# A change to a kernel

A Trainium2 kernel in Tile. Each change is traced through the code before it is run; then its result is given, and at the end why.

## The inputs

From the reference program:

~~~python
D_MODEL = 1024
BATCH = 1
SEQ = 256
DEPTH = 2
GRID_W = 64
CTX_LEN = 256
N_MIXERS = 2
N_LRU_LAYERS = (DEPTH + N_MIXERS - 1) // N_MIXERS
N_ATTN_LAYERS = DEPTH // N_MIXERS
D_RNN = D_MODEL
N_LRU_BLOCKS = 8
LRU_BLOCK = D_RNN // N_LRU_BLOCKS
CONV_W = 4
LRU_C = 8.0
HEAD_DIM = 64
N_HEADS = D_MODEL // HEAD_DIM
N_KV_HEADS = 4
KV_GROUP = N_HEADS // N_KV_HEADS
ROPE_THETA = 10000.0
Q_BLOCK = 128
N_EXPERTS = 16
N_EXPERT_GROUPS = 4
EXPERTS_PER_GROUP = N_EXPERTS // N_EXPERT_GROUPS
TOP_K = 2
EXPERT_FF = 512
N_MOD = 6
EPS = 1e-6
kernel_name = "hybrid_rglru_gqa_grouped_moe_dit"
~~~

The reference program's inputs, by name, type and shape:

~~~text
x: float32 [1, 256, 1024]
c: float32 [1, 1024]
ctx: float32 [1, 256, 1024]
c_ctx: float32 [1024]
ada_w: float32 [2, 1024, 6144]
ada_b: float32 [2, 6144]
norm_mix_w: float32 [2, 1024]
norm_ffn_w: float32 [2, 1024]
lru_in_w: float32 [1, 1024, 2048]
lru_conv_w: float32 [1, 4, 1024]
lru_conv_b: float32 [1, 1024]
lru_gate_a_w: float32 [1, 2, 8, 128, 128]
lru_gate_a_b: float32 [1, 2, 1024]
lru_gate_x_w: float32 [1, 2, 8, 128, 128]
lru_gate_x_b: float32 [1, 2, 1024]
lru_lambda: float32 [1, 2, 1024]
lru_out_w: float32 [1, 1024, 1024]
attn_qkv_w: float32 [1, 1024, 1536]
attn_q_norm_w: float32 [1, 64]
attn_k_norm_w: float32 [1, 64]
attn_o_w: float32 [1, 1024, 1024]
router_w: float32 [1024, 16]
router_b: float32 [16]
moe_w1: float32 [2, 16, 1024, 512]
moe_w3: float32 [2, 16, 1024, 512]
moe_w2: float32 [2, 16, 512, 1024]
~~~

## The kernel

This version passes the check below. Parts that the changes do not touch are left out, as marked.

~~~python
import itertools
from contextlib import ExitStack
import concourse.bass as bass
import concourse.tile as tile
from concourse import mybir
from concourse._compat import with_exitstack
F32 = mybir.dt.float32
F32R = mybir.dt.float32r
BF16 = mybir.dt.bfloat16
I32 = mybir.dt.int32
AF = mybir.ActivationFunctionType
ALU = mybir.AluOpType
AX = mybir.AxisListType
ET = mybir.EngineType
D = 1024
NK = 8
E = 16
FF = 512
# ... lines 19 to 25 left out
NV = 5
# ... lines 27 to 30 left out
FIRST = 4
# ... lines 32 to 47 left out
def hybrid_kernel(ctx: ExitStack, tc: tile.TileContext, x, c, ctxt, c_ctx, ada_w, ada_b, norm_mix_w, norm_ffn_w,
# ... lines 49 to 53 left out
    cp = ctx.enter_context(tc.tile_pool(reuse_waits="tile", name="const", bufs=1))
    wp = ctx.enter_context(tc.tile_pool(reuse_waits="tile", name="weights", bufs=NW))
    banks = {}
    def open_banks(name):
        banks["ctx"] = ExitStack()
        banks["pool"] = banks["ctx"].enter_context(tc.tile_pool(reuse_waits="tile", name=name, bufs=8, space=PSUM))
    open_banks("psum0")
    dp = ctx.enter_context(tc.tile_pool(reuse_waits="tile", name="dram", bufs=1, space=bass.MemoryType.DRAM))
# ... lines 62 to 66 left out
        if dbg is not None and name in dbg:
            nc.gpsimd.dma_start(dbg[name], ap)
    jobs = []
    live = {}
    state = {"sent": 0, "held": 0}
    counts, wanted, issued = {}, {}, []
# ... lines 73 to 76 left out
    def send(pool=wp):
# ... lines 78 to 83 left out
        if key[0] in ("w1", "w2", "w3") and key[2] >= FIRST:
            i, k = key[1:]
            if (i, k) not in wanted:
                cnk, eok = counts[i]
                wanted[i, k] = (nc.values_load(cnk[0:1, k:k + 1], engines=[ET.SP], min_val=0, max_val=512),
                                nc.values_load(eok[0:1, k:k + 1], engines=[ET.SP], min_val=0, max_val=E - 1))
# ... lines 90 to 109 left out
        live[key] = t, pool
# ... lines 111 to 116 left out
    def mm3(pb, wh, wl, xh, xl, start, stop):
        nc.tensor.matmul(pb, wh, xh, start=start, stop=False, skip_group_check=True)
        nc.tensor.matmul(pb, wh, xl, start=False, stop=False, skip_group_check=True)
        nc.tensor.matmul(pb, wl, xh, start=False, stop=stop, skip_group_check=True)
# ... lines 121 to 137 left out
    def moe_jobs(i):
        for e in range(E):
            for name, w, d in (("w1", moe_w1, 0), ("w3", moe_w3, 0), ("w2", moe_w2, 1)):
                for k in [e - d] + ([e] if d and e == E - 1 else []):
                    if 0 <= k < FIRST:
                        add_job((name, i, k), [(0, 4096, w[i, k].rearrange("(k p) f -> p k f", p=128))])
                    elif k >= FIRST:
# ... lines 145 to 159 left out
    ip = init.enter_context(tc.tile_pool(reuse_waits="tile", name="init", bufs=1, side="right"))
# ... lines 161 to 217 left out
        for dst, at in ((lt_b, C_LT), (io_b, C_IO), (dup_b, C_DUP)):
# ... lines 219 to 221 left out
    adx = ctx.enter_context(tc.tile_pool(reuse_waits="tile", name="adx", bufs=2))
# ... lines 223 to 303 left out
    def biases(i, conds):
        B, nj = vec(i, SH_F), len(conds)
        pr = bank()
        for z, j in enumerate(conds):
            for k in range(NK):
                nc.tensor.matmul(pr[:, z * E:(z + 1) * E], B[:, k, j:j + 1].to_broadcast([128, 128]), rw[:, k, :],
                                 start=k == 0, stop=k == NK - 1)
        nc.vector.tensor_add(rbb[:, 0:nj, :], pr[:, 0:nj * E].rearrange("p (j e) -> p j e", j=nj),
                             rb.unsqueeze(1).to_broadcast([128, nj, E]))
    class Router:
        def __init__(self, i, chunks, pool):
            self.i, self.chunks, self.pool = i, chunks, pool
            C = len(chunks)
# ... lines 317 to 399 left out
        def logits(self, n):
# ... lines 401 to 404 left out
            nc.vector.scalar_tensor_tensor(self.lg[:, n, :], pl[:, 0:E], self.ss[n], rbb[:, self.conds.index(j), :], ALU.mult, ALU.add)
    def project_out(R, src, key, fill=()):
        C = len(R.chunks)
# ... lines 408 to 452 left out
    with tc.tile_pool(reuse_waits="tile", name="big0", bufs=1) as bp:
        hctx = ExitStack()
        hctx.enter_context(tc.manual_schedule(engines={ET.Pool}))
        hp = hctx.enter_context(tc.tile_pool(reuse_waits="tile", name="h0", bufs=1))
# ... lines 457 to 478 left out
        with tc.tile_pool(reuse_waits="tile", name="n0", bufs=2) as n0, \
                tc.manual_schedule(engines={ET.PE, ET.Activation, ET.DVE}):
# ... lines 481 to 495 left out
        with tc.tile_pool(reuse_waits="tile", name="m0", bufs=1) as mp:
# ... lines 497 to 527 left out
                        r[m, d] = t
                return r
            def back(b, uc, r, pg):
                e = {}
                for d in range(2):
                    col = d * 8 + b
                    e[d] = mp.tile([128, 512], F32, tag=f"e{d}", name=f"e{d}")
                    nc.scalar.activation(e[d], r[0, d], AF.Exp, scale=k8n[:, col:col + 1])
                    nc.scalar.activation(r[0, d], r[0, d], AF.Tanh, scale=k4[:, col:col + 1])
                gl = mp.tile([128, 512], F32, tag="gl", name="gl")
                nc.scalar.activation(gl, pg, AF.Gelu_apprx_tanh)
                for d in range(2):
                    nc.scalar.activation(r[0, d], r[0, d], AF.Sqrt)
                hs = {}
                for d in range(2):
                    nc.vector.tensor_mul(r[1, d], r[1, d], uc)
                    nc.vector.scalar_tensor_tensor(r[0, d], e[d], 1.0, r[0, d], ALU.add, ALU.mult)
                    nc.vector.tensor_mul(r[1, d], r[1, d], r[0, d])
                    h = r[0, d]
                    if d == 0:
                        nc.vector.tensor_tensor_scan(h, e[d], r[1, d], 0.0, ALU.mult, ALU.add)
                    else:
                        nc.vector.tensor_tensor_scan(h[:, 255::-1], e[d][:, 255::-1], r[1, d][:, 255::-1], 0.0,
                                                     ALU.mult, ALU.add)
                        nc.vector.tensor_tensor_scan(h[:, 511:255:-1], e[d][:, 511:255:-1], r[1, d][:, 511:255:-1],
                                                     h[:, 0:1], ALU.mult, ALU.add)
                    hs[d] = h
                nc.vector.tensor_add(hs[0], hs[0], hs[1])
                nc.vector.tensor_mul(yT[:, b, :], hs[0], gl)
            u = front(0)
            pg = product("ing", 0)
            split("in", 1)
            tables(mp)
            for b in range(8):
                r = gate_mm(b, *u[1:])
                if b < 7:
                    split("ing", b + 1)
                    split_gates(b + 1)
                nxt = front(b + 1) if b < 7 else None
                ras = [ada_mm(*t) for t in EARLY[b]]
                back(b, u[0], r, pg)
                if b < 7:
                    pg = product("ing", b + 1)
                for t, ra in zip(EARLY[b], ras):
                    ada_sum(*t, ra)
                if b < 6:
                    split("in", b + 2)
                if b == 5:
                    zero = mp.tile([128, 256], F32, name="zero")
                    nc.gpsimd.memset(zero, 0.0)
                    for a in range(4):
                        nc.gpsimd.dma_start(yr0[a * 128:(a + 1) * 128, :].rearrange("p (b f) -> p b f", b=4),
                                            zero.unsqueeze(1).to_broadcast([128, 4, 256]))
                u = nxt
            for _ in range(2):
                send()
        show("yT0", yT)
        hctx.close()
        with tc.tile_pool(reuse_waits="tile", name="o0", bufs=2) as op:
            R0 = Router(0, [0, 1, 2, 3], op)
            with tc.manual_schedule(engines={ET.PE}):
                R0.spreads()
                adas(*FILL[0])
                project_out(R0, yT, "out", FILL[1])
    show("xr0", xr)
    def moe(R, after=None):
        with ExitStack() as ctx2:
            ctx2.enter_context(tc.manual_schedule(engines={ET.PE}))
            moe_(R, ctx2.enter_context(tc.tile_pool(reuse_waits="tile", name=f"route{R.i}", bufs=1, side="right")),
                 after is not None)
        if after is not None:
            for k in (("w1", E - 2), ("w3", E - 2), ("w2", E - 2), ("w1", E - 1)):
                done((k[0], R.i, k[1]), False)
            after(R.yr)
    def moe_(R, rp, early):
        i, chunks, conds, hr, yr, lg = R.i, R.chunks, R.conds, R.hr, R.yr, R.lg
        C = len(chunks)
        T = 128 * C
        NX = 2
        xg = [rp.tile([128, D], F32, name=f"xg{a}") if i == 0 else xr[:, a, :] for a in range(NX)]
# ... lines 608 to 614 stand in the diff
            cg = cst[:, C_CG:C_CG + C * E].rearrange("p (c e) -> p c e", c=C)
            def small(shape, name, dt=F32):
                return q.tile(shape, dt, name=name, bufs=1)
            G4 = C * 4
            mx = small([128, C], "mx")
            nc.vector.tensor_reduce(mx, lg, AX.X, ALU.max)
            p = small([128, C, E], "p")
            nc.vector.tensor_sub(p, lg, mx.unsqueeze(2).to_broadcast([128, C, E]))
            nc.scalar.activation(p, p, AF.Exp)
            nc.vector.tensor_copy(V[:, :, :, 0], cst[:, C_P:C_P + 1].unsqueeze(2).to_broadcast([128, C, E]))
            nc.vector.tensor_copy(V[:, :, :, 1], cg)
            nc.vector.tensor_reduce(mx, p, AX.X, ALU.add)
            nc.vector.reciprocal(mx, mx)
            nc.vector.tensor_mul(p, p, mx.unsqueeze(2).to_broadcast([128, C, E]))
            show(f"p{i}", p)
            ltm = cst[:, C_LM:C_LM + 16]
            def ranks(v, n, name):
                v3 = v.rearrange("p (n i) -> p n i", i=4)
                vj = v3.unsqueeze(2).to_broadcast([128, n, 4, 4])
                vi = v3.unsqueeze(3).to_broadcast([128, n, 4, 4])
                gt = small([128, n, 4, 2, 4], name + "g")
                nc.vector.tensor_tensor(gt[:, :, :, 1, :], vj, vi, ALU.is_equal)
                nc.vector.tensor_tensor(gt[:, :, :, 0, :], vj, vi, ALU.is_gt)
                nc.vector.tensor_mul(gt[:, :, :, 1, :], gt[:, :, :, 1, :],
                                     ltm.rearrange("p (i j) -> p i j", i=4).unsqueeze(1).to_broadcast([128, n, 4, 4]))
                rk = small([128, n * 4], name + "r")
                nc.vector.tensor_reduce(rk, gt.rearrange("p n i t j -> p (n i) (t j)"), AX.X, ALU.add)
                return rk
            pf = p.rearrange("p c e -> p (c e)")
            rk = ranks(pf, G4, "k1")
            m = small([128, C * E], "m")
            nc.vector.tensor_scalar(m, rk, 1.5, None, ALU.is_lt)
            pm = rp.tile([128, C * E], F32, name="pm")
            nc.vector.tensor_mul(pm, pf, m)
            gs = small([128, G4], "gs")
            nc.vector.tensor_reduce(gs, pm.rearrange("p (n i) -> p n i", i=4), AX.X, ALU.add)
            gk = ranks(gs, C, "k2")
            nc.vector.tensor_scalar(gk, gk, 0.5, None, ALU.is_lt)
            mb = small([128, C * E], "mb", BF16)
            for t in (mb, m):
                nc.vector.tensor_mul(t.rearrange("p (n i) -> p n i", i=4), m.rearrange("p (n i) -> p n i", i=4),
                                     gk.unsqueeze(2).to_broadcast([128, G4, 4]))
            pp = bank()
            for n in range(C):
                nc.tensor.matmul(pp[:, n * E:(n + 1) * E], lt_b, mb[:, n * E:(n + 1) * E], start=True, stop=n == 0)
                for n2 in range(n):
                    nc.tensor.matmul(pp[:, n * E:(n + 1) * E], ones_b, mb[:, n2 * E:(n2 + 1) * E], start=False,
                                     stop=n2 == n - 1)
            pcn = bank()
            for n in range(C):
                nc.tensor.matmul(pcn[:, 0:E], ones_b, mb[:, n * E:(n + 1) * E], start=n == 0, stop=n == C - 1)
            cn = rp.tile([128, E], I32, name="cn")
            cnf = rp.tile([128, E], F32, name="cnf")
            ps1 = rp.tile([128, C * E], F32, name="ps1")
            nc.vector.tensor_mul(pm, pf, m)
            mx = rp.tile([128, C], F32, name="mx")
            nc.vector.tensor_reduce(mx, pm.rearrange("p (c e) -> p c e", c=C), AX.X, ALU.add)
            nc.vector.scalar_tensor_tensor(ps1, pp[:, 0:C * E], 1.0, m, ALU.add, ALU.mult)
            nc.vector.tensor_copy(cn, pcn[:, 0:E])
            nc.vector.tensor_copy(cnf, pcn[:, 0:E])
            show(f"cn{i}", cn)
            gate = rp.tile([128, C, E], F32, name="gate")
            def values(lo, hi, gv):
                for s in range(3):
                    nc.vector.tensor_copy(V[:, :, lo:hi, 2 + s], gv[:, :, lo:hi])
                    if s < 2:
                        nc.vector.tensor_sub(gv[:, :, lo:hi], gv[:, :, lo:hi], V[:, :, lo:hi, 2 + s])
            def gates():
                nc.vector.reciprocal(mx, mx)
                nc.vector.tensor_mul(gate, pm.rearrange("p (c e) -> p c e", c=C), mx.unsqueeze(2).to_broadcast([128, C, E]))
                values(0, FIRST, gate)
        ps1v = ps1.rearrange("p (c e) -> p c e", c=C)
        work = ExitStack()
        wk = work.enter_context(tc.tile_pool(reuse_waits="tile", name=f"moe{i}", bufs=2))
        banks["ctx"].close()
        mp = work.enter_context(tc.tile_pool(reuse_waits="tile", name=f"psm{i}", bufs=2, space=PSUM))
        def mbank(tag, bufs):
            return mp.tile([128, 512], F32, tag=tag, name=tag, bufs=bufs)
        class Lists:
            def __init__(self, e, b0, nb, pool, tag):
                self.e, self.b0, self.nb, self.pool, self.tag = e, b0, nb, pool, tag
            def match(self):
                self.ohs = []
                w = 128 * self.nb
                for n in range(C):
                    oh = wk.tile([128, w], BF16, tag=f"oh{self.tag}", name="oh", bufs=2 * C if self.tag == "m" else C)
                    at = (ps1v if self.e < FIRST else psp)[:, n, self.e:self.e + 1]
                    if self.b0 == 0:
                        nc.vector.tensor_scalar(oh[:, 0:w], io_b[:, 0:w], at, None, ALU.is_equal)
                    else:
                        nc.vector.tensor_scalar(oh[:, 0:w], io_b[:, 0:w], 128.0 * self.b0, at, ALU.add, ALU.is_equal)
# ... lines 706 to 712 stand in the diff
                        nc.tensor.matmul(self.pr[:, b * NV + lo:b * NV + hi], self.ohs[n][:, b * 128:(b + 1) * 128],
                                         V[:, n, self.e, lo:hi], start=n == 0, stop=n == C - 1)
                if hi == NV:
                    self.r1 = wk.tile([128, w], BF16, tag=f"r1{self.tag}", name="r1", bufs=2)
                    nc.vector.tensor_copy(self.r1, self.pr[:, 0:w])
            def tokens(self):
                m, tag = self.nb, self.tag
                pr = self.pr[:, 0:m * NV].rearrange("p (e c) -> p e c", e=m)
                f = wk.tile([128, m], F32, tag=f"ft{tag}", name="ft", bufs=1)
                nc.vector.tensor_reduce(f, pr[:, :, 0:2], AX.X, ALU.add)
                self.gi = self.pool.tile([128, m], I32, tag=f"gi{tag}", name="gi", bufs=1 if tag == "x" else E)
                nc.vector.tensor_scalar(self.gi, f, 1.0, cst[:, C_J:C_J + 1], ALU.mult, ALU.add)
            def index(self):
                m, w, tag = self.nb, self.nb * NV, self.tag
                px = mbank("pa", 1)
                for v in range(3):
                    nc.tensor.matmul(px[:, v * w:(v + 1) * w], dup_b[:, v * 128:(v + 1) * 128], self.r1,
                                     start=True, stop=True)
                r = wk.tile([128, 4, m, NV], F32, tag=f"r{tag}", name="r", bufs=1)
                nc.vector.tensor_copy(r[:, 0].rearrange("p e c -> p (e c)"), self.r1)
                bufs = 1 if tag == "x" else E
                nc.vector.tensor_copy(r[:, 1:4].rearrange("p v e c -> p (v e c)"), px[:, 0:3 * w])
                yi = self.pool.tile([128, 4, m], I32, tag=f"yi{tag}", name="yi", bufs=bufs)
                f = wk.tile([128, 4, m], F32, tag=f"f{tag}", name="f", bufs=1)
                nc.vector.tensor_add(f, r[:, :, :, 1], r[:, :, :, 0])
                for z, v in enumerate((0, 1, 2, 2)):
                    nc.vector.tensor_scalar(yi[:, z], f[:, z], float(1 << v), cst[:, C_J + v:C_J + v + 1], ALU.mult, ALU.add)
                gt = self.pool.tile([128, 4, m], F32, tag=f"gt{tag}", name="gt", bufs=bufs)
                nc.vector.tensor_add(gt, r[:, :, :, 4], r[:, :, :, 3])
                nc.vector.tensor_add(gt, gt, r[:, :, :, 2])
                self.yi, self.gt = yi, gt
        def gather(dst, idx, rows=128):
            nc.gpsimd.indirect_dma_start(out=dst[0:rows, :], out_offset=None, in_=hr[:, :],
                                         in_offset=bass.IndirectOffsetOnAxis(ap=idx[0:rows, :], axis=0),
                                         bounds_check=T - 1, oob_is_err=False)
        def turn(src, hT, act=True):
            for s in range(2):
                pb = mbank("tp", 2)
                for k in range(4):
                    kk = 4 * s + k
                    nc.tensor.transpose(pb[:, k * 128:(k + 1) * 128], src[:, kk * 128:(kk + 1) * 128], ident)
                dst = hT[:, 4 * s:4 * s + 4, :].rearrange("p k t -> p (k t)")
                if R.plain:
                    R.scaled(dst, pb, s, s == 1)
                elif act:
                    nc.scalar.activation(dst, pb, AF.Copy)
                else:
                    nc.vector.tensor_copy(dst, pb)
        def up(b, hT, W1, W3, s):
            p1, p3 = mbank("up", 2), mbank("up", 2)
            for pw, W in ((p1, W1), (p3, W3)):
                at = 0
                for v, t0, _ in BLOCKS[b][1]:
                    G, Tn, fg = 1 << v, 128 >> v, FF >> v
                    for k in range(NK):
                        for g in range(G):
                            nc.tensor.matmul(pw[g * Tn:(g + 1) * Tn, at:at + fg], hT[:, k, t0:t0 + Tn],
                                             W[:, k, g * fg:(g + 1) * fg], start=k == 0, stop=k == NK - 1,
                                             skip_group_check=True)
                    at += fg
            nc.scalar.activation(s[:, 0:at], p1[:, 0:at], AF.Silu)
            nc.vector.tensor_mul(s[:, 0:at], s[:, 0:at], p3[:, 0:at])
        def flip(b, s, aT, tag="pa"):
            fg = sum(FF >> v for v, _, _ in BLOCKS[b][1])
            pa = mbank(tag, 1 if tag == "pa" else 2)
            for q in range(fg // 128):
                nc.tensor.transpose(pa[:, q * 128:(q + 1) * 128], s[:, q * 128:(q + 1) * 128], ident)
            for lo in range(0, fg, 256):
                nc.vector.tensor_copy(aT[:, lo:min(fg, lo + 256)], pa[:, lo:min(fg, lo + 256)])
        def row(e, b):
            return ys[(e + b) % 2] if i else ys[3 if b else e % 3]
        def down(bk, aT, W2, ls, b, e):
            y, yo, ao = row(e, b), 0, 0
            for v, _, z in BLOCKS[bk][1]:
                G, Tn, nq, dg = 1 << v, 128 >> v, 4 >> v, D >> v
                order = sorted(range(4), key=lambda f: (f % nq, f))
                for h in range(2 if G == 1 else 1):
                    py = mbank("py", 2)
                    wd = min(dg, 512)
                    for at, f in enumerate(order):
                        g, q = divmod(f, nq)
                        for j in range(G):
                            nc.tensor.matmul(py[j * Tn:(j + 1) * Tn, 0:wd],
                                             aT[:, ao + q * 128 + g * Tn:ao + q * 128 + (g + 1) * Tn],
                                             W2[:, f, j * dg + h * 512:j * dg + h * 512 + wd],
                                             start=at == 0, stop=at == 3, skip_group_check=True)
                    dst, gate = y[:, yo + h * 512:yo + h * 512 + wd], ls.gt[:, z, b:b + 1]
                    if i == 1:
                        nc.vector.scalar_tensor_tensor(dst, py[:, 0:wd], gate, R.gfv[v][:, h * 512:h * 512 + wd],
                                                       ALU.mult, ALU.mult)
                    elif h == 0:
                        nc.vector.tensor_scalar(dst, py[:, 0:wd], gate, None, ALU.mult)
                    else:
                        nc.scalar.activation(dst, py[:, 0:wd], AF.Copy, scale=gate)
                nc.gpsimd.indirect_dma_start(out=yr[:, :].rearrange("r (g f) -> (r g) f", g=G),
                                             out_offset=bass.IndirectOffsetOnAxis(ap=ls.yi[:, z, b:b + 1], axis=0),
                                             in_=y[:, yo:yo + dg], in_offset=None, bounds_check=T * G - 1,
                                             oob_is_err=False, compute_op=ALU.add)
                yo, ao = yo + dg, ao + nq * 128
        def pick(n, base, fn, none=None):
            with tc.If(n > base + 64) as c0:
                with tc.If(n > base + 96) as c1:
                    fn(0)
                with c1.Else():
                    fn(3)
            with c0.Else():
                with tc.If(n > base + 32) as c1:
                    fn(1)
                with c1.Else():
                    with tc.If(n > base) as c2:
                        fn(2)
                    if none is not None:
                        with c2.Else():
                            none()
        main = [ET.PE, ET.Activation, ET.DVE, ET.Pool]
# ... lines 828 to 834 stand in the diff
                gather(xh, info[e].gi[:, 1:2])
        def new_hT():
            return wk.tile([128, NK, 128], F32, tag="hTe", name="hTe")
        def order():
            key = rp.tile([128, E], F32, name="key")
            nc.vector.scalar_tensor_tensor(key, cnf, 16.0, cst[:, C_KEY:C_KEY + E], ALU.mult, ALU.add)
            pk = ys[0][:, 0:E * E].rearrange("p (k e) -> p k e", k=E)
            nc.vector.tensor_tensor(pk, key.unsqueeze(1).to_broadcast([128, E, E]),
                                    key.unsqueeze(2).to_broadcast([128, E, E]), ALU.is_gt)
            nc.vector.tensor_reduce(key, pk, AX.X, ALU.add)
            nc.vector.tensor_tensor(pk, key.unsqueeze(1).to_broadcast([128, E, E]),
                                    cst[:, C_RANK + 16 * i:C_RANK + 16 * i + 16].unsqueeze(2).to_broadcast([128, E, E]),
                                    ALU.is_equal)
            t = ys[1][:, 0:C * E * E].rearrange("p (c k e) -> p c k e", c=C, k=E)
            def placed(dst, src):
                nn = src.shape[1]
                nc.vector.tensor_mul(t[:, 0:nn], pk.unsqueeze(1).to_broadcast([128, nn, E, E]),
                                     src.unsqueeze(2).to_broadcast([128, nn, E, E]))
                nc.vector.tensor_reduce(dst, t[:, 0:nn], AX.X, ALU.add)
            cnk = rp.tile([128, E], I32, name="cnk")
            eok = rp.tile([128, E], I32, name="eok")
            ck = rp.tile([128, 1, E], F32, name="ck")
            for d, src in ((cnk, cnf), (eok, cst[:, C_E:C_E + E])):
                placed(ck, src.unsqueeze(1))
                nc.vector.tensor_copy(d, ck[:, 0])
            gp = rp.tile([128, C, E], F32, name="gp")
            placed(psp, ps1v)
            placed(gp, gate)
            values(FIRST, E, gp)
            return cnk, eok
        def lists(e):
# ... lines 866 to 872 stand in the diff
            for t, ra in late["ras"]:
                ada_sum(*t, ra)
                yield
            for a in range(2):
                sx[a] = adx.tile([128, FF], F32, tag="ra", name=f"sx{a}")
                nc.gpsimd.memset(sx[a], 0.0)
            gains = R.gains()
            for _ in gains:
# ... lines 881 to 916 stand in the diff
        def weights(e, *names):
            return [take((w, i, e)).rearrange("p (k f) -> p k f", k=4 if w == "w2" else NK) for w in names]
        def rest(b, e, n, hT, W1, W3):
            with tc.If(n > 128 * b):
                W2, = weights(e, "w2")
                one = Lists(e, b, 1, wk, "x")
                one.match()
                one.collect()
                one.tokens()
                one.index()
                gather(xh, one.gi[:, 0:1])
                turn(xh, hT)
                up(0, hT, W1, W3, sr)
                aT2 = wk.tile([128, FF], F32, tag="aT2", name="aT2", bufs=1)
                flip(0, sr, aT2, "py")
                down(0, aT2, W2, one, 0, 3 * e + 2)
                if b + 1 < C:
                    rest(b + 1, e, n, hT, W1, W3)
        sr = wk.tile([128, FF], F32, name="sr", bufs=1) if C > 2 else None
        def ups(e, n, n1, hT, nxt):
            W1, W3 = weights(e, "w1", "w3")
            def ahead():
                if e + 1 < E:
                    turn(xg[(e + 1) % NX], nxt)
            def first(v):
                up(v, hT, W1, W3, sx[e % 2])
                ahead()
                if v == 0:
                    with tc.If(n > 128):
                        turn(xh, hT)
                        pick(n, 128, lambda v1: up(v1, hT, W1, W3, sx[2 + e % 2]))
                        if C > 2:
                            rest(2, e, n, hT, W1, W3)
            def none():
                with tc.If(n1 > 0):
                    ahead()
            pick(n, 0, first, none if n1 is not None else None)
        def downs(e, n):
            W2, = weights(e, "w2")
            def more(v):
                flip(v, sx[2 + e % 2], aT1, "py")
                down(v, aT1, W2, info[e], 1, e)
            def second(v):
                down(v, aT, W2, info[e], 0, e)
                if v == 0:
                    with tc.If(n > 128):
                        pick(n, 128, more)
            pick(n, 0, second)
        for e in range(E + 1):
            n1 = None
            if e < E:
                if e + 1 < E:
# ... lines 969 to 978 stand in the diff
                if e + 1 < E:
                    fetch_next(e + 1)
                if e + 3 < E:
                    fetch(e + 3)
            if e > 0:
                downs(e - 1, nb)
                if e + 1 < E:
# ... lines 986 to 992 stand in the diff
            n, nb = n1, n
        work.close()
        open_banks(f"psum{i + 1}")
    actx = ExitStack()
    late = {}
    def spare(name, dt=F32R):
        return wp.tile([128, 4096], dt, tag="w", name=name)
    def enter(yr):
        def pool(name, bufs=1):
            return actx.enter_context(tc.tile_pool(reuse_waits="tile", name=name, bufs=bufs))
        hlo = pool("h1").tile([128, NK, 512], F32R, name="hlo1")
        bp = pool("big1")
        kT = bp.tile([128, 4, 512], F32R, name="kT")
        kTl = bp.tile([128, 4, 512], F32R, name="kTl")
        vv = bp.tile([128, 4, 256], F32, name="vv")
        ap = pool("a1")
        def wide(name, dt=F32R):
            return spare(name, dt).rearrange("p (k f) -> p k f", k=NK)
        wkv, wkvl, hhi = wide("wkv"), wide("wkvl"), wide("hhi")
        misc = spare("misc", F32)
        qd = [misc[:, 2048 + 1024 * z:3072 + 1024 * z].rearrange("p (h b f) -> p h b f", h=8, b=2) for z in range(2)]
        gf = [misc[:, 2048 + 1024 * z:3072 + 1024 * z] for z in range(2)]
        n1 = ExitStack()
        yp = n1.enter_context(tc.tile_pool(reuse_waits="tile", name="n1", bufs=1))
        ys = [misc[:, 1024 * z:1024 * z + 1024] for z in range(2)] + [yp.tile([128, D], F32, name=f"y{z}") for z in (2, 3)]
        A, B = scale_vec(1, SC_M, 96, "am1"), vec(1, SH_M)
        def parts(key, hi, lo, k, low):
            w = take(key).rearrange("p (k f) -> p k f", k=NK)[:, k, :]
            nc.scalar.activation(hi[:, k, :], w, AF.Copy)
            low.tensor_sub(lo[:, k, :], w, hi[:, k, :])
        with tc.manual_schedule(engines={ET.PE, ET.Activation, ET.DVE, ET.Pool}):
            for k in range(NK):
                parts(("qkv", 2), wkv, wkvl, k, (nc.vector, nc.gpsimd)[k % 2])
            for j in (1, 0):
                spread(gf[j], vec(0, G_F), j)
        rope = ap.tile([128, 2, 2, 2, 64], F32, name="rope", bufs=1)
        for m in range(2):
            for n in range(2):
                cos = cst[:, C_COS + n * 64:C_COS + n * 64 + 64]
                sin = cst[:, C_SIN + n * 64:C_SIN + n * 64 + 64].rearrange("p (a t f) -> p a t f", a=2, t=2)
                nc.vector.tensor_mul(rope[:, m, n, 0, :], cos, qkw[:, m, :])
                wv = qkw[:, m, :].rearrange("p (a t f) -> p a t f", a=2, t=2)
                sv = rope[:, m, n, 1, :].rearrange("p (a t f) -> p a t f", a=2, t=2)
                for t in range(2):
                    nc.vector.tensor_mul(sv[:, :, t, :], sin[:, :, t, :], wv[:, :, 1 - t, :])
        order = tc.manual_schedule(engines={ET.PE})
        order.__enter__()
        biases(1, [1])
        warm = ap.tile([128, 1], F32, name="warm", bufs=1)
        nc.scalar.activation(warm, gf[0][:, 0:1], AF.Square)
        nc.scalar.activation(warm, warm, AF.Sqrt)
        ss, kvs = {}, {}
        for a in (2, 3, 0, 1):
            state["after"] = nc.sync.dma_start(ys[a], yr[a * 128:(a + 1) * 128, :])
        done(("w2", 0, E - 1))
        done(("w3", 0, E - 1), False)
        done(("qkv", 2), False)
        wq, wql = wide("wq"), wide("wql")
        def gain(a):
            (nc.gpsimd, nc.vector)[a // 2].tensor_mul(ys[a], ys[a], gf[a // 2])
        def add(a):
            nc.vector.tensor_add(xr[:, a, :], xr[:, a, :], ys[a])
            junk = ap.tile([128, D], BF16, tag="rtmp", name="junk", bufs=1)
            ss[a] = ap.tile([128, 1], F32, tag="ss", name="ss", bufs=4)
            nc.scalar.activation(junk, xr[:, a, :], AF.Square, accum_out=ss[a])
            nc.scalar.activation(ss[a], ss[a], AF.Sqrt, bias=eps, scale=1.0 / D)
        def modulated(a):
            nc.vector.reciprocal(ss[a], ss[a])
            if a < 2:
                nc.scalar.activation(ys[a], xr[:, a, :], AF.Copy, scale=ss[a])
            else:
                nc.vector.tensor_scalar(ys[a], xr[:, a, :], ss[a], None, ALU.mult)
        def turn(a):
            j, ts = a // 2, slice(a * 128, a * 128 + 128)
            pbs = [bank(), bank()]
            for h in range(2):
                for k in range(4):
                    nc.tensor.transpose(pbs[h][:, k * 128:(k + 1) * 128], ys[a][:, (4 * h + k) * 128:(4 * h + k + 1) * 128],
                                        ident)
            for h in range(2):
# ... lines 1073 to 1165 left out
        with tc.manual_schedule(engines={ET.PE, ET.Activation, ET.DVE, ET.Pool}):
# ... lines 1167 to 1210 left out
        order.__exit__(None, None, None)
# ... lines 1212 to 1229 left out
    combos = [(pr, u, n) for pr in range(8) for u in range(2) for n in range(2)]
    class Heads:
# ... lines 1232 to 1236 left out
        def score(self, pr, u, n):
            h = 2 * pr + u
# ... lines 1239 to 1241 left out
            for sl in (slice(256, 512), slice(0, 128), slice(128, 256)) if pr == 0 else (slice(0, 512),):
# ... lines 1243 to 1252 left out
            self.pes[pr, u, n] = pe
        def flip(self, pr, u, n):
            pe = self.pes.pop((pr, u, n))
# ... lines 1256 to 1258 left out
            dst = self.pT[:, 2 * (pr % 2) + u, :, n * 128:(n + 1) * 128]
            if n == 0 and (u == 0 or pr > 3):
# ... lines 1261 to 1263 left out
        def weigh(self, pr):
            kv = pr // 2
            ob = bank()
            for s in range(4):
                for u in range(2):
                    nc.tensor.matmul(ob[64 * u:64 * u + 64, 0:256], self.vv[:, s, kv * 64:kv * 64 + 64],
                                     self.pT[:, 2 * (pr % 2) + u, s, :], start=s == 0, stop=s == 3, skip_group_check=True)
            nc.scalar.activation(oT[:, pr, :], ob[:, 0:256], AF.Copy)
# ... lines 1272 to 1279 left out
    with actx:
        heads = Heads()
        for t in range(len(combos) + 7):
            heads.step(t)
            next(late["steps"], None)
            if t in ADA_AT:
                f = FILL[2][ADA_AT.index(t)]
# ... lines 1287 to 1289 left out
    wx = ctx.enter_context(tc.tile_pool(reuse_waits="tile", name="weights1", bufs=WX))
    for _ in range(WX):
        send(wx)
    late["gp"] = ctx.enter_context(tc.tile_pool(reuse_waits="tile", name="gains", bufs=1, side="right"))
    with ExitStack() as _:
        with tc.tile_pool(reuse_waits="tile", name="o1", bufs=2) as op:
            R1 = Router(1, [2, 3], op)
            with tc.manual_schedule(engines={ET.PE}):
# ... lines 1298 to 1302 left out
def _constants():
# ... lines 1304 to 1331 left out
    a[:, C_KEY:C_KEY + 16] = np.where(x < FIRST, 65536 + 16384 * (FIRST - 1 - x), E - 1 - x)
    for i in range(2):
        a[:, C_RANK + 16 * i:C_RANK + 16 * i + 16] = list(range(FIRST)) + [FIRST + r for r in ORDERS[i]]
# ... lines 1335 to 1360 left out
~~~

## The check

Each version is built for the chip and then run in the instruction-level simulator with its race detector on. The run must end, and the outputs must be finite and agree with the reference within bounds. A version can fail by a data race, a semaphore race, a deadlock, NaN or inf, wrong values, a read of memory that it has not written, or a refusal by the build. The simulator fills memory that was never written with NaN and refuses most reads of bytes that still belong to an earlier tile. Tile gives a tile its slot at its first write; tiles of one tag take their slots in the order in which the code first writes them, while other ready work may be reordered; a deadlock over slots is found when the kernel is built.

## Change 1, to the kernel above

~~~diff
--- before.py
+++ after.py
@@ -608,7 +608,7 @@
         xh = rp.tile([128, D], F32, name="xh")
         sx = [rp.tile([128, FF], F32, name=f"sx{a}") if i == 0 or a > 1 else None for a in range(4)]
         ys = [rp.tile([128, D], F32, name=f"y{a}") for a in range(4)] if i == 0 else [xr[:, 2 + a, :] for a in range(2)]
-        for t in xg + [xh] + sx[0:2] if i == 0 else [xh]:
+        for t in xg + sx[0:2] if i == 0 else []:
             nc.gpsimd.memset(t, 0.0)
         with tc.tile_pool(reuse_waits="tile", name=f"r{i}", bufs=1) as q:
             V = rp.tile([128, C, E, NV], BF16, name="V")
@@ -706,7 +706,7 @@
                     self.ohs.append(oh)
             def collect(self, lo=0, hi=NV):
                 if lo == 0:
-                    self.pr = mbank("ls", 1) if self.tag == "m" else mbank("py", 2)
+                    self.pr = mbank("ls", 1) if self.tag == "m" and self.e != 1 else mbank("py", 2)
                 w = self.nb * NV
                 for b in range(self.nb):
                     for n in range(C):
@@ -828,7 +828,7 @@
         info, npool = {}, {}
         psp = rp.tile([128, C, E], F32, name="psp")
         def fetch(e):
-            npool[e] = nc.values_load((cn if e < FIRST else cnk)[0:1, e:e + 1], engines=[ET.Pool], min_val=0, max_val=T)
+            npool[e] = nc.values_load((cn if e < FIRST else counts[i][0])[0:1, e:e + 1], engines=[ET.Pool], min_val=0, max_val=T)
             pick(npool[e], 0, lambda v: gather(xg[e % NX], info[e].gi[:, 0:1], BLOCKS[v][0]))
         def fetch_next(e):
             with tc.If(npool[e] > 128):
@@ -866,7 +866,7 @@
             info[e] = Lists(e, 0, 2, rp, "m")
             info[e].match()
         def load_n(e):
-            return nc.values_load((cn if e < FIRST else cnk)[0:1, e:e + 1], engines=main, min_val=0, max_val=T)
+            return nc.values_load((cn if e < FIRST else counts[i][0])[0:1, e:e + 1], engines=main, min_val=0, max_val=T)
         hT = new_hT()
         def beside():
             banks["spare"] = lambda: mbank("up", 2)
@@ -881,36 +881,36 @@
                 yield
             banks.pop("spare")
         other = beside() if i == 1 else iter(())
-        work.enter_context(tc.manual_schedule(engines={ET.DVE, ET.Activation}))
+        work.enter_context(tc.manual_schedule(engines={ET.DVE, ET.Activation, ET.Pool}))
         lists(0)
         info[0].collect(0, 2)
         info[0].tokens()
         fetch(0)
         next(other, None)
+        lists(1)
         gates()
-        info[0].collect(2, NV)
-        lists(1)
-        fetch_next(0)
-        info[1].collect()
+        info[1].collect(0, 2)
         info[1].tokens()
         fetch(1)
+        info[0].collect(2, NV)
         next(other, None)
-        info[0].index()
+        nc.gpsimd.memset(xh, 0.0)
+        fetch_next(0)
+        info[1].collect(2, NV)
         lists(2)
-        info[2].collect()
-        info[2].tokens()
         next(other, None)
-        info[1].index()
-        lists(3)
         next(other, None)
-        info[2].index()
-        info[3].collect()
         turn(xg[0], hT)
         next(other, None)
-        fetch(2)
-        work.enter_context(tc.manual_schedule(engines={ET.Pool}))
-        cnk, eok = counts[i] = order()
-        lists(4)
+        def others():
+            info[0].index()
+            info[2].collect()
+            info[2].tokens()
+            fetch(2)
+            info[1].index()
+            lists(3)
+            info[2].index()
+            info[3].collect()
         n, nb = load_n(0), None
         aT = wk.tile([128, 512], F32, name="aT", bufs=1)
         aT1 = wk.tile([128, 512], F32, name="aT1", bufs=1)
@@ -969,10 +969,14 @@
                     n1 = load_n(e + 1)
                 nxt = new_hT() if e + 1 < E else None
                 ups(e, n, n1, hT, nxt)
+                if e == 0:
+                    others()
                 hT = nxt
                 if e + 2 < E:
                     done(("w1", i, e))
                     done(("w3", i, e))
+                if e == 1:
+                    info[4].collect()
                 if e + 3 < E:
                     info[e + 3].tokens()
                     info[e + 3].index()
@@ -986,7 +990,10 @@
                     done(("w2", i, e - 1))
             if e < E:
                 flip(0, sx[e % 2], aT)
-                if e + 4 < E:
+                if e == 0:
+                    counts[i] = order()
+                    lists(4)
+                elif e + 4 < E:
                     info[e + 4].collect()
                 if e + 5 < E:
                     lists(e + 5)
~~~

### Trace

1. The hunks, in order.
- Memset loop: `xh` leaves the list; for i == 1 the list is empty.
- `collect`: expert 1's `pr` moves from PSUM tag "ls" (1 slot) to tag "py" (2 slots).
- `fetch` and `load_n`: `cnk` becomes `counts[i][0]`.
- Prologue: Pool joins the manual schedule at once; `lists(1)` moves before `gates()`; expert 1's collect is split into columns 0:2 and 2:5; `memset(xh)` stands before `fetch_next(0)`; the `index`, `collect` and `fetch(2)` calls move into `others()`.
- Loop: `others()` after `ups(0)`; `info[4].collect()` at e == 1; `order()` and `lists(4)` after `flip` at e == 0.

2. `xh`. Is it read before it is written? Its writers are the new `nc.gpsimd.memset(xh, 0.0)` and `gather(xh, ...)`. The memset precedes `fetch_next(0)`, and the first reader is `turn(xh, hT)` inside `ups(0)`. All 128 rows of 1024 columns are covered. Its Pool neighbours are the gather into `xg[1]` and the gather into `xh`, which Tile orders by the write-after-write on `xh`.

3. Split accumulation in "ls" for expert 0. `collect(0, 2)` writes columns 0:2 (b = 0) and 5:7 (b = 1); `collect(2, NV)` writes 2:5 and 7:10. Each group opens with `start=n == 0` and closes before the next. The Trainium skill's page "PSUM — Partial Sum Buffer" states that a first matmul clears the bank's written-bits but not its data, and warns about two groups open at once in one bank. Expert 1's `collect(0, 2)` now falls between expert 0's halves, but it goes to a "py" tile, a different bank. The groups stay sequential, and `r1` copies 10 written columns.

4. "py" slots. Expert 1 takes one in the prologue; its last read is the `r1` copy in `info[1].collect(2, NV)`. The next "py" users are in `rest` and `down`, later. PSUM: ls 1, py 2, pa 1, tp 2, up 2 make 8 banks, no new tag.

5. Tag "ohm", `bufs=2 * C`, C tiles per expert, so two experts at a time. Order: lists(0), lists(1), last reads of 0 at `info[0].collect(2, NV)`, of 1 at `info[1].collect(2, NV)`, then lists(2) takes 0's slots. In `others()`: `info[2].collect()`, lists(3) into 1's slots, `info[3].collect()`. After `flip` at e = 0: lists(4), and `if e + 5 < E: lists(5)`. Experts 2 and 3 are both collected, so 4 and 5 fit. At e = 1: `info[4].collect()`, then at the end `info[5].collect()` and lists(6). At e = 7: collect(11), lists(12), live set 12 only after the collect. At e = 10: lists(15); e = 11: collect(15). Each slot is freed earlier in code order.

6. Tag "ls", one slot. pr0's last read is the `r1` copy in the prologue. pr2: collect and `tokens` in `others()`. pr3: collected last in `others()`, last read by `info[3].tokens()` at e = 0. Then e = 1 runs `info[4].collect()`, `info[4].tokens()`, and at its end `info[5].collect()`; e = 2 reads pr5 with `info[5].tokens()` before `info[6].collect()`. One live tile at every point.

7. Tag "r1m", two slots. Writes and last reads in order: r1(0) and r1(1) in the prologue; `info[0].index()` frees r1(0); `info[2].collect()` writes r1(2); `info[1].index()` frees r1(1); `info[2].index()`; `info[3].collect()` writes r1(3), read by `info[3].index()` at e = 0. r1(4) and its index sit together at e = 1; r1(5) is read at e = 2. Never three live.

8. `xg` with NX = 2. Does a gather overwrite rows still to be turned? `fetch(2)` writes `xg[0]` in `others()`, after `turn(xg[0], hT)`. Its reader is `ahead()` in `ups(1)`: `turn(xg[2 % 2], nxt)`. `fetch(3)` at e = 0 writes `xg[1]` after `ups(0)` turned it. `fetch(4)` at e = 1 writes `xg[0]` after `ups(1)`. The last, `fetch(15)` at e = 12, writes `xg[1]` after `ups(12)` turned expert 13, and `ups(14)` reads it. `fetch_next(1)` at e = 0 uses `npool[1]` and `info[1].gi` from the prologue.

9. `counts[i]`, now set at the end of e = 0. `fetch(e + 3)` at e = 0 is expert 3, below FIRST, and reads `cn`; `fetch(4)` comes at e = 1. `load_n(4)` comes at e = 3. The third reader is `send`: `cnk, eok = counts[i]` for jobs with `key[2] >= FIRST`. New before the assignment are `done(("w1", i, 0))` and `done(("w3", i, 0))`. If these send a job for expert 4, the trace raises a missing key. The job order is w1(0), w3(0), w1(1), w3(1), w2(0), ..., so w1(4) is job 2 + 3·3 = index 11. With two jobs done, the ring would need 10 tiles of `[128, 4096]` 4-byte, 16 KiB each, 160 KiB a partition. NW, WX and `done` are left out, so the reach cannot be fixed from the printed lines.

10. `order()` scratch. `pk` lives in `ys[0]`, `t` in `ys[1]`. At the end of e = 0 no `downs` has run; `downs(0)` at e = 1 writes `row(0, 0)` = `ys[0]` afterwards. `rest` at e = 0 writes `row(2, 0)`: `ys[2]` for i = 0, and it needs C > 2, true only there. For i = 1, `ys` is `xr[:, 2:4]`, and `beside()` may still read it: there are five `next(other)` calls before and five after, all ahead of `order()`. `pk` and `t` are fully written before each read.

11. `V`, `gate`, `psp`. `gates()` fills columns 2:5 for experts 0 to 3 before `info[0].collect(2, NV)`; `info[1].collect(0, 2)` reads columns 0:2, written in routing. `values(FIRST, E, gp)` writes experts 4 to 15 before `info[4].collect()`. `placed(psp, ps1v)` precedes lists(4). `values(0, FIRST, gate)` subtracts in place only on columns 0:4, which `gp[4:16]` does not select. `yi` and `gt` of expert 0 are written in `others()` before `downs(0)`.

12. Manual order on PE, DVE, ACT and Pool. With the slots of steps 5 to 7 freed earlier in code order, a queue kept in code order likely has no cycle over those three tags. For i = 1 the interleaved `beside()` work uses "up" banks; parts of it are left out. "pa": each `px` is copied out in `index` before `flip` takes the slot. No pool grows.

13. Weighing. No printed line shows a fault. The riskiest new access is expert 1's split collect between expert 0's halves, closed by `self.e != 1 else mbank("py", 2)`. The open risk is step 9, a build failure if `send` reaches expert 4 during e = 0, which rests on unseen lines and needs a very deep ring. The version is expected to pass.

Verdict before the run: it passes the check (chance of passing: 77 in 100).

### Result

The version passed the check.

## Why change 1 passed

A near version deadlocked:

~~~text
DeadlockException: Deadlock detected!
Tile w_3181 (needed by I-3182, InstDMACopy from kernel.py::101) is waiting for a slot of tag 'w' (without tag= or offset=, a tile's tag is its name) of pool 'weights' (bufs=7); all of that tag's slots are held by w_1634, w_1758, w_1772, w_1814, w_1828, w_1885, w_2058.
Tile ls_2236 (needed by I-2237, InstMatmult from kernel.py::713) is waiting for a slot of tag 'ls' (without tag= or offset=, a tile's tag is its name) of pool 'psm0' (bufs=1); all of that tag's slots are held by ls_2182.
If the tiles on a line above must be live at the same time, raise bufs= for their tag or give some of them another tag.
[cut]
~~~

From that version to this one:

~~~diff
--- before.py
+++ after.py
@@ -707,5 +707,5 @@
             def collect(self, lo=0, hi=NV):
                 if lo == 0:
-                    self.pr = mbank("ls", 1) if self.tag == "m" else mbank("py", 2)
+                    self.pr = mbank("ls", 1) if self.tag == "m" and self.e != 1 else mbank("py", 2)
                 w = self.nb * NV
                 for b in range(self.nb):
~~~

The tightest place is the one-slot PSUM tag "ls". The change issues `info[1].collect(0, 2)` between `info[0].collect(0, 2)` and `info[0].collect(2, NV)`, so the `pr` tiles of experts 0 and 1 are live together. The clause `self.e != 1` sends expert 1's tile to `mbank("py", 2)`, whose two slots are otherwise unused until `rest` and `down`.

The near version lacks that clause. Expert 1's tile asks for "ls" while expert 0's tile holds it. The slot frees only after `info[0].collect(2, NV)` and the `r1` copy. Those matmuls stand behind expert 1's on PE, which `moe` keeps in code order with `tc.manual_schedule(engines={ET.PE})`. The message shows this: `ls_2236`, needed by matmul I-2237, waits for tag 'ls' with bufs=1, held by `ls_2182`; pool 'psm0' is layer 0's, and its first two "ls" tiles in code order are those of experts 0 and 1, so expert 1's tile waits and expert 0's holds. The wait of `w_3181` on 'weights' is likely downstream, since those tiles are read by stalled matmuls. In the earlier kernel both used "ls" safely because `info[0].collect(2, NV)` came before `info[1].collect()`.

The rule comes from the message: tiles live at the same time need more bufs or another tag. A deadlock found while building gives no program, so nothing reaches a chip.

The trace in hindsight. Steps 3 and 6 decided it: expert 1 goes to "py", leaving one live "ls" tile; step 13 named the closing clause. Step 3 argued from written-bits rather than the slot count that the near version broke. Step 9 rested on left-out lines (`done`, NW, WX); the pass settles that `send` does not read `counts[i]` early, and the near version's message gives 'weights' bufs=7, below the 10 that step 9 required in layer 0; layer 1 also has the WX tiles of `weights1`, a number that is not printed. Steps 10 and 12 rested on `ada_sum` and `R.gains()`, which `beside()` calls and whose bodies are left out; the pass settles them for the build and the simulator run only.

To carry over. When a reorder places one object's first write between two halves of another's use of a one-slot pool tag, list the live tiles of that tag in code order. On a manually ordered engine, give the new tile another tag, give the tag more `bufs`, or let the holder's last use come first.
